# A change to a kernel

A Trainium2 kernel in raw Bass. Each change is traced through the code before it is run; then its result is given, and at the end why.

## The inputs

From the reference program:

~~~python
D_MODEL = 1024
BATCH = 1
SEQ = 512
DEPTH = 2
HEAD_DIM = 64
ROPE_THETA = 10000.0
NORM_EPS = 1e-6
BLOCK = 128
A_HEADS = 6
IDX_HEADS = 8
IDX_DIM = 64
TOPK_MAX = 256
B_GROUPS = ((128, 1), (512, 4), (2048, 16))
B_HEADS_PER_GROUP = 4
B_HEADS = B_HEADS_PER_GROUP * len(B_GROUPS)
C_HEADS = 8
C_KV_HEADS = 2
C_WINDOW = 128
N_BRANCHES = 3
D_FF = 4 * D_MODEL
IN_WIDTHS = (A_HEADS * HEAD_DIM, HEAD_DIM, HEAD_DIM,
             IDX_HEADS * IDX_DIM, IDX_DIM, IDX_HEADS,
             B_HEADS * HEAD_DIM, B_HEADS * HEAD_DIM, B_HEADS * HEAD_DIM,
             C_HEADS * HEAD_DIM, C_KV_HEADS * HEAD_DIM, C_KV_HEADS * HEAD_DIM,
             N_BRANCHES * D_MODEL)
IN_WIDTH = sum(IN_WIDTHS)
SB_HEADS = 4
MLA_HEADS = 4
RWKV_HEADS = 8
SB_WIDTH = SB_HEADS * HEAD_DIM
MLA_WIDTH = MLA_HEADS * HEAD_DIM
RWKV_WIDTH = RWKV_HEADS * HEAD_DIM
MIX_WIDTH = SB_WIDTH + MLA_WIDTH + RWKV_WIDTH
MLA_Q_LORA = 192
MLA_KV_LORA = 128
MLA_NOPE_DIM = 64
MLA_ROPE_DIM = 32
def setup_inputs(seed=0):
    out = dict(first_inputs(seed))
    for name, value in second_inputs(seed + 1).items():
        if name != "x":
            out[name + "_2"] = value
    return out
def setup_inputs(seed=0):
    import zlib
    import numpy as np
    out = dict(_drawn_inputs(seed))
    spreads = {}
    factors = {'idx_k_norm': 3.262,
     'sinks': 8.0,
     'mla_q_norm_2': 8.0,
     'mla_kv_norm_2': 8.0,
     'rwkv_w2_2': 3.809,
     'rwkv_a0_2': 6.695,
     'rwkv_gn_g_2': 8.0,
     'rwkv_gn_b_2': 8.0,
     'ffn_conv_b_2': 8.0}
    for name, (base, spread) in spreads.items():
        noise = np.random.default_rng([zlib.crc32(name.encode()), seed]).standard_normal(out[name].shape)
        drawn = base * np.exp(spread * noise) if base else spread * noise
        out[name] = __import__('jax').numpy.asarray(drawn.astype(out[name].dtype))
    for name, factor in factors.items():
        out[name] = (out[name] * factor).astype(out[name].dtype)
    return out
~~~

## The kernel

This version passes the check below. Parts that the changes do not touch are left out, as marked.

~~~python
from contextlib import ExitStack
import numpy as np
import concourse.bass as bass
from concourse import mybir
F32 = mybir.dt.float32
F32R = mybir.dt.float32r
I32 = mybir.dt.int32
ALU = mybir.AluOpType
ACT = mybir.ActivationFunctionType
AX_X = mybir.AxisListType.X
P = 128
L = 512
D = 1024
DC = D // P
TB = L // P
DEPTH = 2
HD = 64
# ... lines 18 to 24 left out
T_IK, T_AQ, T_AK, T_IQ, T_BQ, T_BK, T_CQ, T_CK = 0, 1, 4, 5, 9, 15, 21, 25
N_QK = 27
# ... lines 27 to 34 left out
S1_V = N_PROJ1
# ... lines 36 to 40 left out
P1_ATTN, P1_MLP, P1_IK, P1_SINK, P1_FINAL, P1_NSINK = 0, 8, 16, 17, 25, 40
# ... lines 42 to 45 left out
SB_HEADS, MLA_HEADS = 4, 4
Q_LORA, NOPE, RD = 192, 64, 32
QW = NOPE + RD
PAIRS, CH = 4, 64
# ... lines 50 to 70 left out
    def up(self, instruction, by=1):
        instruction.then_inc(self.sem, by)
        self.n += by
        return self.sem, self.base + self.n
class Banks:
    def __init__(self, start=0, count=8):
        self.fills, self.at, self.next, self.count = [start] * 8, {}, 0, count
    def plan(self, name):
        b = self.next
        self.next = (b + 1) % self.count
        self.fills[b] += 1
        self.at[name] = (b, self.fills[b], 0)
    def plan_body(self, names, times):
        at = []
        before = list(self.fills)
# ... lines 86 to 94 left out
def build(nc, d, debug=False, stop=None):
    ctx = ExitStack()
    with ctx:
# ... lines 98 to 110 left out
        prm = place("prm", 8896, 200)
        small = place("small", 9096, 64)
        ctx.enter_context(nc.sbuf_tensor("fence", [P, ROOM], F32))
        ps = ctx.enter_context(nc.psum_tensor("ps", [P, 8, L], F32))
        SHARED = ("rope_arg", "rope_sin", "squared", "root", "normed", "o_kept", "h_ready", "mixed", "w_hi", "w_lo",
                  "sq_used", "u_hi", "u_lo", "m_hi", "ahead", "ln_out", "spread", "turned", "part_hi", "part_lo", "next_hi",
                  "next_lo", "kept_prm", "u_lo_dve")
# ... lines 118 to 124 stand in the diff
        for turn, names in enumerate((SHARED + EVEN, SHARED + ODD)):
            sems = []
            own = [sem(f"{n}_{turn}") for n in ("act_own", "dve_own", "loaded")]
            sets.append((sems, [sem(f"bank{b}_full_{turn}") for b in range(8)], [sem(f"bank{b}_read_{turn}") for b in range(8)],
                         [sem(f"raw{i}_landed_{turn}") for i in range(4)], {n: sem(f"{n}_{turn}") for n in names}, *own))
        stored = sem("stored")
        sems, full, read, landed, S, act_own, dve_own, loaded = sets[0]
        def close_block():
            nonlocal sems, full, read, landed, S, act_own, dve_own, loaded
            nums = [x.num for x in sems]
            assert sorted(nums) == list(range(min(nums), max(nums) + 1))
            sems, full, read, landed, S, act_own, dve_own, loaded = sets[1 if sems is sets[0][0] else 0]
# ... lines 137 to 139 left out
        blk = cst[:, C1_BLK:C1_BLK + P]
        causal = cst[:, C1_CAUSAL:C1_CAUSAL + P]
        u_hi, u_lo = place("u_hi", 9160, DC, L, dt=F32R), place("u_lo", 13256, DC, L, dt=F32R)
        qk = place("qk", 34488, N_QK, L)
        av, bv = place("av", 48312, TB, HD), place("bv", 48568, TB, 12 * HD)
        cv, iw = place("cv", 51640, TB, 2 * HD), place("iw", 52152, TB, IDX_HEADS)
        cos, sin = place("cos", 52184, L)[:, :], place("sin", 52696, L)[:, :]
        four = place("four", 17352, 4, L)
        swp, ikn, iksq = four[:, 0:2, :], four[:, 2, :], four[:, 3, :]
        rstd = place("rstd", 19400, L)[:, :]
# ... lines 150 to 154 left out
        def weight_room(tag, at, raws, width=2048, split_at=None):
# ... lines 156 to 163 left out
        def fetch_ahead(sy, raw, w, k, width):
            for j in range(2):
                sy.dma_start(raw[:, j, 0:width], w[bass.ds(layer, 1), k + j, :, 0:width].rearrange("a p c -> p (a c)"))\
                  .then_inc(S["ahead"], 16)
            sy.wait_ge(S["ahead"], 32)
# ... lines 169 to 172 left out
        def come_ahead(sy):
            for j in range(2):
                sy.sem_inc(landed[j], 16)
        def bank_to_fill(pe, jobs, name, it=None):
            b, n, per = jobs.at[name]
            if per:
                pe.wait_ge(read[b], it * per + (n - 1))
            elif n > 1:
                pe.wait_ge(read[b], n - 1)
            return b
        def bank_filled(eng, jobs, name, it=None):
# ... lines 184 to 186 left out
        def read_of(jobs, name, it=None):
# ... lines 188 to 220 left out
        def token_inverse(dve, jobs, name, own, roots=1, eps=1e-6):
            b = bank_filled(dve, jobs, name)
            nc.vector.tensor_scalar(token_cols, ps[:, b, 0:2 * TB:2], 1.0 / D, eps, ALU.mult, ALU.add).then_inc(read[b], 1)
            dve.wait_ge(S["root"], roots)
            dve.wait_ge(*own.up(nc.vector.reciprocal(token_cols, token_cols)))
            nc.vector.tensor_copy(flat[:, :, :], token_cols.unsqueeze(2).to_broadcast([P, TB, P])).then_inc(S["spread"], 1)
# ... lines 227 to 241 left out
        def split_normed(act):
            for c in range(DC):
                act.wait_ge(S["normed"], c + 1)
                nc.scalar.activation(u_hi[:, c, :], normed[:, c, :], ACT.Copy).then_inc(S["u_hi"], 1)
        def low_part(eng, ops, c, done):
            eng.wait_ge(S["u_hi"], c + 1)
            ops.tensor_tensor(u_lo[:, c, :], normed[:, c, :], u_hi[:, c, :].bitcast(F32), ALU.subtract).then_inc(done, 1)
        def wait_low(pe, c):
            pe.wait_ge(S["u_lo_dve" if c % 2 else "u_lo"], c // 2 + 1)
        def norm_root(act, jobs, name, r):
            act.wait_ge(*read_of(jobs, name))
            nc.scalar.activation(r, r, ACT.Sqrt).then_inc(S["root"], 1)
# ... lines 254 to 258 left out
        def norm_apply(dve, gain, r, x, dst=None, lo=False):
            for c in range(DC):
                if c >= 4 and dst is None:
                    dve.wait_ge(S["u_lo"], c - 3)
# ... lines 263 to 269 left out
        def split_u_hi(act, x):
            for c in range(DC):
                act.wait_ge(S["normed"], c + 1)
                nc.scalar.activation(u_hi[:, c, :], x[:, c % 4, :], ACT.Copy).then_inc(S["u_hi"], 1)
        def lo_chunk(eng, x, c):
            eng.wait_ge(S["u_hi"], c + 1)
            eng.tensor_tensor(u_lo[:, c, :], x[:, c % 4, :], u_hi[:, c, :].bitcast(F32), ALU.subtract).then_inc(S["u_lo"], 1)
# ... lines 277 to 287 left out
        def product3(out, w_hi, w_lo, x_hi, x_lo, start, stop):
            nc.tensor.matmul(out, w_hi, x_hi, start=start, stop=False)
            nc.tensor.matmul(out, w_hi, x_lo, start=False, stop=False)
            return nc.tensor.matmul(out, w_lo, x_hi, start=False, stop=stop)
        def arriving(pe, tiles):
            for c in range(DC):
                pe.wait_ge(S["u_hi"], c + 1)
                for out, w_hi, w_lo in tiles:
                    nc.tensor.matmul(out, w_hi[:, c, :], u_hi[:, c, :], start=(c == 0), stop=False)
                    nc.tensor.matmul(out, w_lo[:, c, :], u_hi[:, c, :], start=False, stop=False)
                wait_low(pe, c)
                ms = [nc.tensor.matmul(out, w_hi[:, c, :], u_lo[:, c, :], start=False, stop=(c == DC - 1)) for out, w_hi, w_lo in tiles]
            return ms
        def dense_tile(pe, jobs, name, W, k, half, first_wait=None, it=None, x=None, first=0):
            b = bank_to_fill(pe, jobs, name, it)
            x_hi, x_lo = (u_hi, u_lo) if x is None else x
            w_hi, w_lo = (w[:, k % 2, 0:2048].rearrange("p (k c) -> p k c", c=256)[:, :, half * P:(half + 1) * P]
                          for w in W[1:])
            for c in range(DC):
                if first_wait is not None:
                    pe.wait_ge(first_wait, c + 1 + first)
# ... lines 309 to 327 stand in the diff
            nc.vector.tensor_tensor(WA_lo[:, i, :], WA_raw[:, i, :], WA_hi[:, i, :].bitcast(F32), ALU.subtract)\
              .then_inc(S["next_lo"], 1)
        SLABS2 = (10, 2, 3, 6, 7, 4, 5, 8, 9, 0, 1)
        WP_raw, WP_lo = place("raw_p", 17352, 3, 2048), place("w_lo_p", 17352, 3, 2048, dt=F32R)
        WP_hi = place("w_hi_p", 23496, 2, 2048, dt=F32R)
        SWAP_TO, SWAP_AT = 256 - RD, P + 64
        NORM_GAIN, NORM_SHIFT = 48, 56
        def fetch_next2(sy, layer, room):
            sy.wait_ge(S["kept_prm"], 1)
            sy.dma_start(prm[:, 0:N_P2], d["prm2"][layer:layer + 1].rearrange("a p c -> p (a c)")).then_inc(S["ahead"], 16)
            sy.wait_ge(*room)
            for i in range(AHEAD):
                to = WP_raw[:, i, :].rearrange("p (k c) -> p k c", c=256)
                cols = lambda k, at, n: (d["w2"][layer:layer + 1, k, :, 0:2048]
                                         .rearrange("a p (k c) -> p (a k) c", c=256)[:, :, at:at + n])
                if SLABS2[i] == T2_CQ // 2:
                    sy.dma_start(to[:, :, 0:SWAP_TO], cols(T2_CQ // 2, 0, SWAP_TO)).then_inc(S["ahead"], 16)
                    sy.dma_start(to[:, :, SWAP_TO:256], cols(T2_KRS // 2, SWAP_AT, RD)).then_inc(S["ahead"], 16)
                else:
                    sy.dma_start(to, cols(SLABS2[i], 0, 256)).then_inc(S["ahead"], 16)
        def next_hi2(act, i):
            act.wait_ge(S["ahead"], 16 * (AHEAD + 2))
# ... lines 350 to 356 left out
        jobs = Banks()
        jobs.plan("sum")
        with nc.Block() as block:
            @block.sync
            def _(sy):
                sy.dma_start(swp[:, 0, :].bitcast(I32), d["pos"]).then_inc(landed[0], 16)
                sy.dma_start(cst[:, 0:C1_ID], d["cst1"][:, 0:C1_ID]).then_inc(landed[0], 16)
                for c in range(DC):
                    sy.dma_start(h[:, c, :], d["x"][c]).then_inc(loaded, 16)
                sy.dma_start(cst[:, C1_ID:C1_CAUSAL], d["cst1"][:, C1_ID:C1_CAUSAL]).then_inc(landed[1], 16)
                fetch_next(sy, 0)
                sy.dma_start(cst[:, C1_CAUSAL:N_C1], d["cst1"][:, C1_CAUSAL:N_C1]).then_inc(landed[2], 16)
                sy.wait_ge(landed[2], 16)
            @block.tensor
            def _(pe, jobs=jobs):
                b = bank_to_fill(pe, jobs, "sum")
                pe.wait_ge(landed[1], 16)
# ... lines 374 to 379 left out
            def _(dve, jobs=jobs):
                own = Signal(dve_own)
                dve.wait_ge(landed[0], 32)
# ... lines 383 to 390 left out
                for dst, quarter in ((sin, 0.0), (cos, 0.25)):
# ... lines 392 to 401 left out
                    t = own.up(nc.vector.scalar_tensor_tensor(dst, iksq, -c3, dst, ALU.mult, ALU.add))
# ... lines 403 to 407 left out
                for i in range(AHEAD):
                    next_lo(dve, i)
                token_inverse(dve, jobs, "sum", own)
# ... lines 411 to 413 left out
            def _(act, jobs=jobs):
# ... lines 415 to 419 left out
                for c in range(DC):
                    nc.scalar.activation(squares8[:, c, :], h[:, c, :], ACT.Square).then_inc(S["squared"], 1)
                wave(1, cos)
                for i in range(AHEAD):
                    next_hi(act, i)
                token_root(act, jobs, "sum")
# ... lines 426 to 454 stand in the diff
                    pe.wait_ge(S["w_lo"], i - AHEAD + 1)
                elif i >= FULL_LO:
# ... lines 457 to 464 stand in the diff
            def split_a_lo(eng, i, done):
                eng.wait_ge(S["w_hi"], i + 1)
                eng.tensor_tensor(WA_lo[:, i % 4, :], WA_raw[:, i % 4, :], WA_hi[:, i % 3, :].bitcast(F32), ALU.subtract)\
                   .then_inc(done, 1)
            with nc.Block() as block:
                @block.sync
                def _(sy, jobs=jobs):
                    come_ahead(sy)
                    for i, k in list(enumerate(SLABS))[AHEAD:]:
# ... lines 474 to 480 stand in the diff
                        bs = [bank_to_fill(pe, jobs, ("t", t)) for t in ts]
                        tiles = [(ps[:, b, :], *(w.rearrange("p (k c) -> p k c", c=256)[:, :, t % 2 * P:(t % 2 + 1) * P]
                                                 for w in (WA_hi[:, i % 3, :], WA_lo[:, i % 4, :]))) for b, t in zip(bs, ts)]
                        if ts[0] == 0:
                            ms = arriving(pe, tiles)
                        else:
                            out, w_hi, w_lo = tiles[0]
                            ms = [product3(out, w_hi[:, c, :], w_lo[:, c, :], u_hi[:, c, :], u_lo[:, c, :], c == 0, c == DC - 1)
                                  for c in range(DC)][-1:]
# ... lines 490 to 504 stand in the diff
                        for e in range(2):
                            bank = bank_to_fill(pe, jobs, ("index", b, 2 * hp + e))
                            r = slice(HD * e, HD * e + HD)
# ... lines 508 to 530 stand in the diff
                    split_normed(act)
                    for i in range(AHEAD, FULL_LO):
                        split_a_hi(act, jobs, i)
                    def swap(i, src):
                        if i >= 2:
                            act.wait_ge(S["roped"], i - 1)
                        for q in range(4):
                            o = q ^ 1
                            nc.scalar.activation(halves[32 * q:32 * q + 32, i % 2, :], src[32 * o:32 * o + 32, :],
                                                 ACT.Copy).then_inc(S["swapped"], 1)
                    def index(b, hp):
                        for e in range(2):
                            bank = bank_filled(act, jobs, ("index", b, 2 * hp + e))
                            i = IDX_HEADS * (b - 1) + 2 * hp + e
                            if i >= 2:
                                act.wait_ge(S["iscored"], i - 1)
                            nc.scalar.activation(rel[:, e, 0:(b + 1) * P], ps[:, bank, 0:(b + 1) * P], ACT.Relu,
                                                 scale=HD ** -0.5).then_inc(read[bank], 1)
# ... lines 549 to 554 stand in the diff
                                    nc.scalar.activation(bv[:, tb, 256:768], ps[:, b, :], ACT.Copy).then_inc(read[b], 1)
                                else:
                                    at = 256
                                    nc.scalar.activation(bv[:, tb, 0:256], ps[:, b, 0:256], ACT.Copy)
                                    nc.scalar.activation(av[:, tb, :], ps[:, b, at:at + HD], ACT.Copy)
# ... lines 560 to 571 stand in the diff
                                    nc.scalar.activation(iksq, ikn, ACT.Square).then_inc(S["ik_squared"], 1)
# ... lines 573 to 581 stand in the diff
                                if n - 1 in INDEX_AT:
                                    index(*INDEX[INDEX_AT.index(n - 1)])
                            split_a_hi(act, jobs, i + 3)
                @block.gpsimd
                def _(pool):
                    for c in range(0, DC, 2):
                        low_part(pool, nc.gpsimd, c, S["u_lo"])
                    for i in range(FULL_LO, len(SLABS)):
                        split_a_lo(nc.gpsimd, i, S["slab_lo"])
                @block.vector
                def _(dve, jobs=jobs):
                    own = Signal(dve_own)
                    apply_and_low(dve, P1_ATTN)
                    for i in range(AHEAD, FULL_LO):
                        split_a_lo(nc.vector, i, S["w_lo"])
                    b = bank_filled(dve, jobs, ("t", 0))
                    nc.vector.tensor_copy(ikn, ps[:, b, :]).then_inc(read[b], 1)
                    def rope(i, t, src, done):
                        dve.wait_ge(S["swapped"], 4 * (i + 1))
# ... lines 601 to 608 stand in the diff
                    def index(b, hp):
                        w = (b + 1) * P
                        for e in range(2):
                            hd = 2 * hp + e
                            i = IDX_HEADS * (b - 1) + hd
                            dve.wait_ge(*read_of(jobs, ("index", b, hd)))
                            if i == 0:
                                for tb in range(TB):
                                    dve.wait_ge(*read_of(jobs, ("v", 0, tb)))
                            if hd == 0:
                                nc.vector.tensor_scalar(score[:, b - 1, 0:w], rel[:, e, 0:w], iw[:, b, hd:hd + 1], None,
                                                        ALU.mult).then_inc(S["iscored"], 1)
                            else:
                                dve.wait_ge(S["iscored"], i)
                                nc.vector.scalar_tensor_tensor(score[:, b - 1, 0:w], rel[:, e, 0:w], iw[:, b, hd:hd + 1],
                                                               score[:, b - 1, 0:w], ALU.mult, ALU.add).then_inc(S["iscored"], 1)
                        if hp == IDX_HEADS // 2 - 1:
                            dve.wait_ge(S["iscored"], IDX_HEADS * b)
                            dve.wait_ge(*own.up(nc.vector.tensor_tensor(score[:, b - 1, b * P:w], score[:, b - 1, b * P:w],
                                                                        causal, ALU.add)))
                    def topk():
                        for b in range(1, TB):
                            row = score[:, b - 1, 0:(b + 1) * P]
                            for _ in range(TOPK // 8):
                                yield b
                                dve.wait_ge(*own.up(nc.vector.max(out=small[:, 32:40], in_=row)))
                                dve.wait_ge(*own.up(nc.vector.match_replace(out=row, in_to_replace=small[:, 32:40],
                                                                            in_values=row, imm_value=TAKEN)))
                            dve.wait_ge(*own.up(nc.vector.tensor_scalar(row, row, TAKEN / 2, NEG, ALU.is_gt, ALU.mult)))
                    picks = topk()
                    row = next(picks)
                    rope_bank(0, 1)
                    b = bank_filled(dve, jobs, "ik_sum")
# ... lines 642 to 648 stand in the diff
                    rope(1, T_IK, ikn, (dve_own, 1, own.n))
                    for n, t in enumerate(TILES):
                        if n < 2:
                            continue
                        rope_bank(n, t)
                        if n - 1 in INDEX_AT:
                            index(*INDEX[INDEX_AT.index(n - 1)])
                        for _ in range(2 + n % 2):
                            if row is not None and n - 1 >= INDEX_AT[row * IDX_HEADS // 2 - 1]:
                                row = next(picks, None)
                    while row is not None:
                        row = next(picks, None)
            close_block()
            b_units = [("B", j, r) for r in range(TB) for j in range(B_GROUP_HEADS // 2)]
            c_units = [("C", j, b) for b in range(TB) for j in range(C_HEADS // 2)]
            a_units = [("A", j, b) for b in range(TB) for j in range(A_HEADS // 2)]
# ... lines 665 to 704 left out
            with nc.Block() as block:
# ... lines 706 to 713 left out
                def _(pe, jobs=jobs):
                    def logits(k):
                        br, j, b = units[k]
                        w = unit_width(units[k])
                        for part in range(2 if br == "B" else 1):
                            for e in range(2):
                                bank = bank_to_fill(pe, jobs, ("logits", k, part, e))
                                r = half(e)
                                if br == "A":
                                    nc.tensor.matmul(ps[:, bank, 0:w], qk[r, T_AQ + j, b * P:(b + 1) * P],
                                                     qk[r, T_AK, 0:w], start=True, stop=True).then_inc(full[bank], 1)
# ... lines 725 to 731 left out
                                else:
                                    for g in (1, 2):
                                        rows = slice(b, L, TB)
# ... lines 735 to 738 left out
                    def turn(k):
                        x, w = exps(k)
                        n = w // P
                        for part, cs in enumerate(turned(k)):
                            if k in BY_DVE:
                                pe.wait_ge(S["scaled_dve"], 2 * BY_DVE.index(k) + 1 + cs[-1] // n)
# ... lines 745 to 755 left out
                    def values(k):
                        br, j, b = units[k]
                        n = unit_width(units[k]) // P
                        for part in range(len(turned(k))):
                            pe.wait_ge(*read_of(jobs, ("pt", k, part)))
                        bank = bank_to_fill(pe, jobs, ("o", k))
                        for c in range(n):
                            for e in range(2):
                                hd = 2 * j + e
                                if br == "A":
                                    v = av[:, c, :]
                                elif br == "C":
                                    v = cv[:, b + 1 - n + c, hd // 4 * HD:(hd // 4 + 1) * HD]
                                elif c < 4:
                                    v = bv[:, c, hd * HD:(hd + 1) * HD]
                                else:
                                    v = bv[:, b, (4 * (c - 3) + hd) * HD:(4 * (c - 3) + hd + 1) * HD]
                                m = nc.tensor.matmul(ps[half(e), bank, 0:P], v, pt[:, k % 2, (e * n + c) * P:(e * n + c + 1) * P],
                                                     start=(c == 0), stop=(c == n - 1), skip_group_check=True)
                        m.then_inc(full[bank], 1)
# ... lines 776 to 792 left out
                def _(act, jobs=jobs):
                    for s0, s1, s2, s3, s4 in steps():
# ... lines 795 to 808 left out
                        if s2 == len(units) - 4:
                            act.wait_ge(S["ahead"], 32)
# ... lines 811 to 830 left out
                def _(dve, jobs=jobs):
                    own = Signal(dve_own)
                    dve.wait_ge(*own.up(nc.vector.tensor_scalar(prm[:, P1_NSINK:P1_NSINK + C_HEADS],
                                                                prm[:, P1_SINK:P1_SINK + C_HEADS], -1.0, None, ALU.mult)))
                    for s0, s1, s2, s3, s4 in steps():
                        if s0 is not None:
# ... lines 837 to 863 left out
                            elif br == "C":
                                sink = slice(2 * j, 2 * j + 2)
                                dve.wait_ge(*own.up(nc.vector.tensor_tensor(mn, part0, prm[:, P1_NSINK:P1_NSINK + C_HEADS][:, sink],
# ... lines 867 to 900 left out
            m_hi, m_lo = place("m_hi", 26568, DC, L, dt=F32R), place("m_lo", 30664, DC, L, dt=F32R)
# ... lines 902 to 912 left out
            with nc.Block() as block:
                @block.sync
                def _(sy, jobs=jobs):
                    def fetch(k, j):
                        sy.dma_start(WC[0][:, j, :], d["w1"][bass.ds(layer, 1), bass.ds(k, 1)].rearrange("a b p c -> p (a b c)"))\
                          .then_inc(landed[j], 16)
# ... lines 919 to 960 left out
                def _(act, jobs=jobs):
                    act.wait_ge(landed[0], 16)
                    nc.scalar.activation(WC[1][:, 0, FIRST:SLOT], WC[0][:, 0, FIRST:SLOT], ACT.Copy).then_inc(S["w_hi"], 1)
                    act.wait_ge(landed[1], 16)
                    split_w_hi(act, WC, 1, 2, SLOT)
                    with act.Fori(0, DC // 2) as it:
                        for q in range(2):
                            act.wait_ge(S["gated"], it * 2 + (q + 1))
                            for j in range(3):
                                b = bank_filled(act, jobs, ("gate", q, j), it)
                                nc.scalar.activation(gate[:, j, :], ps[:, b, :], ACT.Sigmoid).then_inc(read[b], 1)
                                if j == 1:
                                    act.wait_ge(landed[0], it * 32 + 16 * (q + 2))
                                    split_w_hi(act, WC, 0, None, SLOT)
                            act.wait_ge(S["gated"], it * 2 + (q + 2))
                            nc.scalar.activation(m_hi[:, bass.ds(it * 2 + q, 1), :].rearrange("p a c -> p (a c)"), gtmp[:, 0, :],
                                                 ACT.Copy).then_inc(S["m_hi"], 1)
                            act.wait_ge(landed[1], it * 32 + 16 * (q + 2))
# ... lines 979 to 986 left out
                    for k in range(2, N_WO):
                        act.wait_ge(landed[k % 2], 16 * ((N_MERGE + k) // 2 + 1))
# ... lines 989 to 993 left out
                    act.wait_ge(S["ahead"], 16 * AHEAD)
# ... lines 995 to 1002 left out
                def _(dve, jobs=jobs):
                    dve.sem_inc(S["gated"], 1)
                    dve.sem_inc(S["m_lo"], 1)
# ... lines 1006 to 1009 left out
                    with dve.Fori(0, DC // 2) as it:
                        for q in range(2):
                            for j in range(3):
# ... lines 1013 to 1017 left out
                                if j == 0:
                                    dve.wait_ge(S["m_lo"], it * 2 + (q + 1))
# ... lines 1020 to 1025 left out
                            nc.vector.tensor_tensor(gtmp[:, 0, :], gtmp[:, 0, :], gtmp[:, 2, :], ALU.add).then_inc(S["gated"], 1)
# ... lines 1027 to 1029 left out
                            nc.vector.tensor_tensor(m_lo[:, t, :].rearrange("p a c -> p (a c)"), gtmp[:, 0, :],
                                                    m_hi[:, t, :].rearrange("p a c -> p (a c)").bitcast(F32), ALU.subtract)\
                              .then_inc(S["m_lo"], 1)
# ... lines 1033 to 1053 left out
            def row(t):
# ... lines 1055 to 1060 left out
            with nc.Block() as block:
                @block.sync
                def _(sy, jobs=jobs):
                    def fetch(k, j):
                        sy.dma_start(WF[0][:, j, :], d["w1"][bass.ds(layer, 1), bass.ds(k, 1), :, 0:2048]
                                     .rearrange("a b p c -> p (a b c)")).then_inc(landed[j], 16)
# ... lines 1067 to 1078 left out
                    else:
                        for c in (slice(0, C1_ID), slice(C2_CAUSAL, C2_SIN)):
                            sy.dma_start(cst[:, c], d["cst2"][:, c]).then_inc(loaded, 16)
                        for to, frm in ((slice(0, 96), slice(0, 96)), (slice(96, P), slice(64, 96))):
                            sy.dma_start(cst[to, C2_SIN:N_C2], d["cst2"][frm, C2_SIN:N_C2]).then_inc(loaded, 16)
# ... lines 1084 to 1096 left out
                            dense_tile(pe, jobs, ("up", t), WF, t // 2, t % 2, it=hf)
# ... lines 1098 to 1144 left out
                def _(act, jobs=jobs):
                    act.sem_inc(S["w_hi"], AHEAD)
                    for hf in range(2):
                        def split(k):
                            if AHEAD * (hf == 0) <= k < NS:
                                act.wait_ge(landed[k % 2], hf * (8 * NS) + 16 * (k // 2 + 1))
# ... lines 1151 to 1156 left out
                        for t in range(HF):
# ... lines 1158 to 1161 left out
                            nc.scalar.activation(hid_hi[:, row(t), :], hid[:, t % 2, :], ACT.Copy).then_inc(S["m_hi"], 1)
# ... lines 1163 to 1174 left out
                def _(pool):
                    pool.sem_inc(S["w_lo"], AHEAD)
# ... lines 1177 to 1183 left out
                    if layer == DEPTH - 1:
# ... lines 1185 to 1190 left out
                        nc.gpsimd.tensor_copy(i4[HD:P, :, 0, :], i4[HD:P, :, 1, :]).then_inc(S["k_ready"], 1)
# ... lines 1192 to 1243 left out
        before = place("before", 15304, PAIRS, L)[:, :, :]
# ... lines 1245 to 1252 left out
        def shifted_low(eng, ops, c, done):
            eng.wait_ge(S["ln_out"], c + 1)
            ops.tensor_tensor(u_lo[:, c, :], h[:, c, :], u_hi[:, c, :].bitcast(F32), ALU.subtract).then_inc(done, 1)
        for layer in range(DEPTH):
            SLABS = SLABS2
            TILES = [2 * k + half for k in SLABS for half in range(2) if 2 * k + half != T2_KRS]
            AT = {t: n for n, t in enumerate(TILES)}
            HALF = SLABS.index(T2_KRS // 2)
            of_slab = lambda i: [n for n, t in enumerate(TILES) if t // 2 == SLABS[i]]
# ... lines 1262 to 1281 left out
            def slab_ready(pe, i):
                if i == HALF + 1:
                    pe.wait_ge(S["slab_lo_dve"], 1)
                elif i >= AHEAD:
                    pe.wait_ge(S["slab_lo"], i - 1 - (i > HALF + 1))
            with nc.Block() as block:
                @block.sync
                def _(sy, jobs=jobs):
                    come_ahead(sy)
                    for i, k in list(enumerate((*SLABS, S2_V)))[AHEAD:]:
# ... lines 1292 to 1294 left out
                        sy.dma_start(WP_raw[:, i % 3, :],
                                     d["w2"][bass.ds(layer, 1), k, :, 0:2048].rearrange("a p c -> p (a c)"))\
                          .then_inc(landed[i % 3], 16)
# ... lines 1298 to 1300 left out
                        if i == 3:
                            sy.dma_start(mla_w[:, :], d["w2"][bass.ds(layer, 1), S2_MLA, :, 0:2048].rearrange("a p c -> p (a c)"))\
                              .then_inc(landed[3], 16)
                    sy.wait_ge(landed[3], 16)
                @block.tensor
                def _(pe, jobs=jobs):
                    for n, t in enumerate(TILES):
# ... lines 1308 to 1322 left out
                        if n == SUM_AT[0]:
                            b = bank_to_fill(pe, jobs, "cq_sum")
                            pe.wait_ge(S["mla_squared"], 2)
# ... lines 1326 to 1328 left out
                        if n == SUM_AT[1]:
                            b = bank_to_fill(pe, jobs, "ckv_sum")
                            pe.wait_ge(S["mla_squared"], 3)
# ... lines 1332 to 1342 left out
                        if n in KK_AT:
# ... lines 1344 to 1346 left out
                            nc.tensor.matmul(ps[:, b, :], blk, alpha[:, p, :], start=True, stop=True).then_inc(full[b], 1)
# ... lines 1348 to 1350 left out
                    for tb in range(TB):
                        b = bank_to_fill(pe, jobs, ("v", tb))
                        for c in range(DC):
                            tok = slice(tb * P, (tb + 1) * P)
# ... lines 1355 to 1366 left out
                    act.sem_inc(S["w_hi"], AHEAD)
# ... lines 1368 to 1846 left out
            def chain_pe(pe, jobs, c, what):
# ... lines 1848 to 1864 left out
                tok = slice(c * CH, (c + 1) * CH)
# ... lines 1866 to 1878 left out
            def front_pe(pe, jobs, g, what):
# ... lines 1880 to 1882 left out
                for j in range(2 * PAIRS):
                    c, p = 2 * g + j // PAIRS, j % PAIRS
                    tok = slice(c * CH, (c + 1) * CH)
# ... lines 1886 to 2346 left out
                            dense_tile(pe, jobs, ("up", j), W2, j, 1, it=it)
# ... lines 2348 to 2351 left out
                        dense_tile(pe, jobs, ("up", f"t{j}"), W2, j, 1)
# ... lines 2353 to 2585 left out
def _first_weights(w_in, w_a, w_b, w_c, w_o, w_up, w_down):
    o = W_OFF
    r = lambda name, n, at=0: list(range(o[name] + at, o[name] + at + n))
    qk = (r("ik", 64) * 2 + r("aq", 384) + r("ak", 64) * 2 + r("iq", 512) + r("bq", 768) + r("bk", 768) + r("cq", 512)
# ... lines 2590 to 2627 left out
def _second_weights(w_in, w_uq, w_ukv, w2, a2, g2, w_o, w_up, w_down):
# ... lines 2629 to 2637 left out
    swapped = [QW * hd + c for hd in range(MLA_HEADS) for c in r(0, NOPE) + r(NOPE + RD // 2, RD // 2) + r(NOPE, RD // 2)]
# ... lines 2639 to 2674 left out
def layout(x):
# ... lines 2676 to 2683 left out
    prm = np.zeros((DEPTH, P, N_P1), np.float32)
    for l in range(DEPTH):
        prm[l, :, P1_ATTN:P1_ATTN + 8] = _columns(f("attn_norm")[l])
        prm[l, :, P1_MLP:P1_MLP + 8] = _columns(f("mlp_norm")[l])
        prm[l, :, P1_IK] = np.tile(f("idx_k_norm")[l], 2)
# ... lines 2689 to 2695 left out
    prm = np.zeros((DEPTH, P, N_P2), np.float32)
    for l in range(DEPTH):
        for n, at in (("rwkv_mu", P2_MU), ("rwkv_w0", P2_W0), ("rwkv_a0", P2_A0), ("rwkv_k_k", P2_KK), ("rwkv_k_a", P2_KA),
                      ("rwkv_r_k", P2_RK), ("rwkv_gn_g", P2_GNG), ("rwkv_gn_b", P2_GNB), ("mla_kv_norm", P2_KVN),
                      ("ln1_g", P2_LN1G), ("ln1_b", P2_LN1B), ("ln2_g", P2_LN2G), ("ln2_b", P2_LN2B),
                      ("ffn_conv_w", P2_CW), ("ffn_conv_b", P2_CB)):
# ... lines 2702 to 2720 left out
~~~

## The check

Each version is built for the chip and then run in the instruction-level simulator with its race detector on. The run must end, and the outputs must be finite and agree with the reference within bounds. A version can fail by a data race, a semaphore race, a deadlock, NaN or inf, wrong values, a read of memory that it has not written, or a refusal by the build. The simulator fills memory that was never written with NaN and refuses most reads of bytes that still belong to an earlier tile.

## Change 1, to the kernel above

~~~diff
--- before.py
+++ after.py
@@ -118,7 +118,7 @@
         EVEN = ("row_min", "exped", "den_ready", "scaled", "scaled_dve", "first_hi", "hidden_kept", "slab_used", "relu_kept", "hid_sq", "q_kept",
                 "q_ready", "k_ready", "sb_exp", "sb_abs", "sb_soft", "sb_masked", "sb_arg", "sb_weight", "centered",
                 "shifted", "gelu", "added", "w_sum", "w_mean")
-        ODD = ("swapped", "roped", "ik_squared", "ik_normed", "iscored", "gated", "m_lo", "prm_ready", "mla_squared",
+        ODD = ("v_half", "swapped", "roped", "ik_squared", "ik_normed", "iscored", "gated", "m_lo", "prm_ready", "mla_squared",
                "lora_in", "kk_sq", "kk_root", "sq_plus", "nd_ready", "scaled_in", "state_ready", "lora_landed", "slab_lo", "slab_lo_dve",
                "kept_exp", "factored", "biased", "weighed")
         sets = []
@@ -309,19 +309,37 @@
                 m = product3(ps[:, b, :], w_hi[:, c, :], w_lo[:, c, :], x_hi[:, c, :], x_lo[:, c, :],
                              c == 0, c == DC - 1)
             m.then_inc(full[b], 1)
-        SLABS = (0, S1_V, S1_V + 3, 2, 3, 4, 13, 1, 5, 6, 7, 8, 9, 10, 11, 12, S1_V + 1, S1_V + 2)
+        SLABS = (0, S1_V, S1_V + 3, 2, 3, 4, 12, 1, 5, 6, 7, 8, 9, 10, 11, S1_V + 1, S1_V + 2)
+        SHARED_TILE = {T_IK: T_AK, T_CK: T_CK + 1}
+        V_WIDTH = (2 * 256 - 56, 2 * 256)
         WA_raw, WA_lo = place("raw_a", 19912, 4, 2048), place("w_lo_a", 19912, 4, 2048, dt=F32R)
         WA_hi = place("w_hi_a", 28104, 3, 2048, dt=F32R)
         AHEAD = 2
         squares8 = place("squares8", 13256, DC, L)
-        def w1_slab(layer, k):
-            return d["w1"][layer:layer + 1, k].rearrange("a p c -> p (a c)")
+        def w1_pieces(layer, i):
+            k = SLABS[i]
+            to = WA_raw[:, i % 4, :].rearrange("p (k c) -> p k c", c=256)
+            of = lambda k: d["w1"][layer:layer + 1, k, :, 0:2048].rearrange("a p (k c) -> p (a k) c", c=256)
+            if k >= S1_V:
+                first = i if i % 2 else i - 1
+                to = WA_raw[:, i % 4, :].rearrange("p (k c) -> p k c", c=512)
+                rows = slice((i - first) * DC // 2, (i - first + 1) * DC // 2)
+                return [(to[:, :, 256 * e:256 * (e + 1)], of(SLABS[first + e])[:, rows, :]) for e in range(2)]
+            shared = [(t, o) for t, o in SHARED_TILE.items() if t // 2 == k]
+            if not shared:
+                return [(to, of(k))]
+            t, o = shared[0]
+            a, b = t % 2 * P + HD, o % 2 * P
+            at = [(slice(0, a), k, slice(0, a)), (slice(a, a + HD), o // 2, slice(b, b + HD)), (slice(a + HD, 256), k, slice(a + HD, 256))]
+            return [(to[:, :, x], of(j)[:, :, y]) for x, j, y in at if x.start < x.stop]
+        AHEAD_DMAS = 1 + sum(len(w1_pieces(0, i)) for i in range(AHEAD))
         def fetch_next(sy, layer):
             sy.dma_start(prm[:, 0:N_P1], d["prm1"][layer:layer + 1].rearrange("a p c -> p (a c)")).then_inc(S["ahead"], 16)
             for i in range(AHEAD):
-                sy.dma_start(WA_raw[:, i, :], w1_slab(layer, SLABS[i])[:, 0:2048]).then_inc(S["ahead"], 16)
+                for to, of in w1_pieces(layer, i):
+                    sy.dma_start(to, of).then_inc(S["ahead"], 16)
         def next_hi(act, i):
-            act.wait_ge(S["ahead"], 16 * (AHEAD + 1))
+            act.wait_ge(S["ahead"], 16 * AHEAD_DMAS)
             nc.scalar.activation(WA_hi[:, i, :], WA_raw[:, i, :], ACT.Copy).then_inc(S["next_hi"], 1)
         def next_lo(dve, i):
             dve.wait_ge(S["next_hi"], i + 1)
@@ -426,29 +444,31 @@
         close_block()
         for layer in range(DEPTH):
             VPAIR = [i for i, k in enumerate(SLABS) if k >= S1_V][0::2]
-            TILES = [t for k in SLABS if k < S1_V for t in (2 * k, 2 * k + 1) if t < N_QK]
+            of_slab = lambda k: [t for t in (2 * k, 2 * k + 1) if k < S1_V and t < N_QK and t not in SHARED_TILE.values()]
+            TILES = [t for k in SLABS for t in of_slab(k)]
             INDEX = [(b, hp) for b in range(1, TB) for hp in range(IDX_HEADS // 2)]
-            INDEX_AT = [5 + i for i in range(len(INDEX))]
+            INDEX_AT = [4 + i for i in range(len(INDEX))]
             FULL_LO = 3
             def last_of(i):
                 k = SLABS[i]
-                return ("t", min(2 * k + 1, N_QK - 1)) if k < S1_V else ("v", int(i > VPAIR[0] + 1), TB - 1)
+                return ("t", of_slab(k)[-1]) if k < S1_V else ("v", int(i > VPAIR[0] + 1), TB - 1)
+            def landings(i):
+                return 16 * sum(1 if j < AHEAD else len(w1_pieces(0, j)) for j in range(i % 4, i + 1, 4))
             jobs = Banks(count=6)
             halves = ps[:, 6:8, :]
             for i, k in enumerate(SLABS):
                 if i in VPAIR:
                     for tb in range(TB):
                         jobs.plan(("v", VPAIR.index(i), tb))
-                for t in (2 * k, 2 * k + 1):
-                    if k < S1_V and t < N_QK:
-                        jobs.plan(("t", t))
-                        if t == 1:
-                            jobs.plan("ik_sum")
-                        n = TILES.index(t)
-                        if n in INDEX_AT:
-                            b, hp = INDEX[INDEX_AT.index(n)]
-                            for e in range(2):
-                                jobs.plan(("index", b, 2 * hp + e))
+                    if i == VPAIR[0]:
+                        jobs.plan("ik_sum")
+                for t in of_slab(k):
+                    jobs.plan(("t", t))
+                    n = TILES.index(t)
+                    if n in INDEX_AT:
+                        b, hp = INDEX[INDEX_AT.index(n)]
+                        for e in range(2):
+                            jobs.plan(("index", b, 2 * hp + e))
             rel = four[:, 2:4, :]
             def slab_ready(pe, i):
                 if AHEAD <= i < FULL_LO:
@@ -457,8 +477,10 @@
                     pe.wait_ge(S["slab_lo"], i - FULL_LO + 1)
             def split_a_hi(act, jobs, i):
                 if i < len(SLABS):
-                    act.wait_ge(landed[i % 4], 16 * (i // 4 + 1))
-                    if i >= 3:
+                    act.wait_ge(landed[i % 4], landings(i))
+                    if i - 3 == VPAIR[0]:
+                        act.wait_ge(S["v_half"], 1)
+                    elif i >= 3:
                         b, n, _ = jobs.at[last_of(i - 3)]
                         act.wait_ge(full[b], n)
                     nc.scalar.activation(WA_hi[:, i % 3, :], WA_raw[:, i % 4, :], ACT.Copy).then_inc(S["w_hi"], 1)
@@ -474,7 +496,8 @@
                         if i >= 4:
                             b, n, _ = jobs.at[last_of(i - 4)]
                             sy.wait_ge(full[b], n)
-                        sy.dma_start(WA_raw[:, i % 4, :], w1_slab(layer, k)[:, 0:2048]).then_inc(landed[i % 4], 16)
+                        for to, of in w1_pieces(layer, i):
+                            sy.dma_start(to, of).then_inc(landed[i % 4], 16)
                 @block.tensor
                 def _(pe, jobs=jobs):
                     def tile(i, *ts):
@@ -490,15 +513,25 @@
                         for b, m in zip(bs, ms):
                             m.then_inc(full[b], 1)
                     def values(i, s):
-                        w_hi, w_lo = (w.rearrange("p s (k c) -> p k s c", c=256)
-                                      for w in (WA_hi[:, i % 3:i % 3 + 2, :], WA_lo[:, i % 4:i % 4 + 2, :]))
-                        for tb in range(TB):
-                            b = bank_to_fill(pe, jobs, ("v", s, tb))
-                            tok = slice(tb, L, TB) if s == 1 else slice(tb * P, (tb + 1) * P)
-                            out = ps[:, b, :].rearrange("p (s c) -> p s c", c=256)
-                            for c in range(DC):
-                                m = product3(out, u_hi[:, c, tok], u_lo[:, c, tok], w_hi[:, c], w_lo[:, c], c == 0, c == DC - 1)
-                            m.then_inc(full[b], 1)
+                        for kh in range(2):
+                            slab_ready(pe, i + kh)
+                            w_hi, w_lo = (w.rearrange("p (k c) -> p k c", c=512)[:, :, 0:V_WIDTH[s]]
+                                          for w in (WA_hi[:, (i + kh) % 3, :], WA_lo[:, (i + kh) % 4, :]))
+                            for tb in range(TB):
+                                b = bank_to_fill(pe, jobs, ("v", s, tb)) if kh == 0 else jobs.at["v", s, tb][0]
+                                tok = slice(tb, L, TB) if s == 1 else slice(tb * P, (tb + 1) * P)
+                                for k in range(DC // 2):
+                                    c = kh * DC // 2 + k
+                                    m = product3(ps[:, b, 0:V_WIDTH[s]], u_hi[:, c, tok], u_lo[:, c, tok], w_hi[:, k, :], w_lo[:, k, :],
+                                                 c == 0, c == DC - 1)
+                                if kh == 1:
+                                    m.then_inc(full[b], 1)
+                                elif (s, tb) == (0, TB - 1):
+                                    m.then_inc(S["v_half"], 1)
+                                if (s, kh, tb) == (0, 0, 0):
+                                    b = bank_to_fill(pe, jobs, "ik_sum")
+                                    pe.wait_ge(S["ik_squared"], 1)
+                                    nc.tensor.matmul(ps[:, b, :], blk, iksq, start=True, stop=True).then_inc(full[b], 1)
                     def index(b, hp):
                         if b == 1:
                             pe.wait_ge(S["roped"], 1 + TILES.index(T_IQ + hp))
@@ -508,23 +541,18 @@
                             nc.tensor.matmul(ps[:, bank, 0:(b + 1) * P], qk[r, T_IQ + hp, b * P:(b + 1) * P],
                                              qk[r, T_IK, 0:(b + 1) * P], start=True, stop=True).then_inc(full[bank], 1)
                     for i, k in enumerate(SLABS):
-                        slab_ready(pe, i)
                         if i in VPAIR:
-                            slab_ready(pe, i + 1)
                             values(i, VPAIR.index(i))
-                        for t in (2 * k, 2 * k + 1):
-                            if k < S1_V and t < N_QK:
-                                if t == 0:
-                                    tile(i, 0, 1)
-                                elif t > 1:
-                                    tile(i, t)
-                                if t == 1:
-                                    b = bank_to_fill(pe, jobs, "ik_sum")
-                                    pe.wait_ge(S["ik_squared"], 1)
-                                    nc.tensor.matmul(ps[:, b, :], blk, iksq, start=True, stop=True).then_inc(full[b], 1)
-                                n = TILES.index(t)
-                                if n in INDEX_AT:
-                                    index(*INDEX[INDEX_AT.index(n)])
+                        elif k < S1_V:
+                            slab_ready(pe, i)
+                        for t in of_slab(k):
+                            if t == 0:
+                                tile(i, 0, 1)
+                            elif t > 1:
+                                tile(i, t)
+                            n = TILES.index(t)
+                            if n in INDEX_AT:
+                                index(*INDEX[INDEX_AT.index(n)])
                 @block.scalar
                 def _(act, jobs=jobs):
                     act.sem_inc(S["w_hi"], AHEAD)
@@ -549,6 +577,11 @@
                     for i, k in enumerate(SLABS):
                         if i in VPAIR:
                             s = VPAIR.index(i)
+                            if s == 0:
+                                norm_root(act, jobs, "ik_sum", rstd)
+                                act.wait_ge(S["ik_normed"], 1)
+                                swap(1, ikn)
+                            split_a_hi(act, jobs, i + 3)
                             for tb in range(TB):
                                 b = bank_filled(act, jobs, ("v", s, tb))
                                 if s == 1:
@@ -560,12 +593,9 @@
                                     nc.scalar.activation(cv[:, tb, :], ps[:, b, at + HD:at + 3 * HD], ACT.Copy)
                                     nc.scalar.activation(iw[:, tb, :], ps[:, b, at + 3 * HD:at + 3 * HD + IDX_HEADS], ACT.Copy,
                                                          scale=IDX_HEADS ** -0.5).then_inc(read[b], 1)
-                            split_a_hi(act, jobs, i + 3)
                             split_a_hi(act, jobs, i + 4)
                         elif i - 1 not in VPAIR:
-                            for t in (2 * k, 2 * k + 1):
-                                if t >= N_QK:
-                                    continue
+                            for t in of_slab(k):
                                 n = TILES.index(t)
                                 if n == 0:
                                     act.wait_ge(*read_of(jobs, ("t", 0)))
@@ -573,9 +603,6 @@
                                 elif n == 1:
                                     b = bank_filled(act, jobs, ("t", 1))
                                     swap(0, ps[:, b, :])
-                                    norm_root(act, jobs, "ik_sum", rstd)
-                                    act.wait_ge(S["ik_normed"], 1)
-                                    swap(1, ikn)
                                 else:
                                     b = bank_filled(act, jobs, ("t", t))
                                     swap(n, ps[:, b, :])
@@ -601,8 +628,15 @@
                         nc.vector.tensor_tensor(qk[:, t, :], src, cos, ALU.mult).then_inc(*done[:2])
                         dve.wait_ge(*own.up(nc.vector.tensor_tensor(halves[:, i % 2, :], halves[:, i % 2, :], sin, ALU.mult)))
                         dve.wait_ge(done[0], done[2])
-                        nc.vector.tensor_tensor(qk[:, t, :], qk[:, t, :], halves[:, i % 2, :], ALU.add)\
-                          .then_inc(S["roped"], 1)
+                        if t in SHARED_TILE:
+                            lower, upper = slice(0, HD), slice(HD, P)
+                            for to, row, frm in ((SHARED_TILE[t], upper, upper), (SHARED_TILE[t], lower, upper), (t, upper, lower)):
+                                nc.vector.tensor_tensor(qk[row, to, :], qk[frm, t, :], halves[frm, i % 2, :], ALU.add)
+                            nc.vector.tensor_tensor(qk[lower, t, :], qk[lower, t, :], halves[lower, i % 2, :], ALU.add)\
+                              .then_inc(S["roped"], 1)
+                        else:
+                            nc.vector.tensor_tensor(qk[:, t, :], qk[:, t, :], halves[:, i % 2, :], ALU.add)\
+                              .then_inc(S["roped"], 1)
                     def rope_bank(i, t):
                         b = bank_filled(dve, jobs, ("t", t))
                         rope(i, t, ps[:, b, :], (read[b], 1, jobs.at["t", t][1]))
@@ -642,7 +676,7 @@
                     nc.vector.tensor_scalar(rstd, ps[:, b, :], 1.0 / HD, 1e-6, ALU.mult, ALU.add).then_inc(read[b], 1)
                     dve.wait_ge(S["root"], 1)
                     dve.wait_ge(*own.up(nc.vector.reciprocal(rstd, rstd)))
-                    nc.vector.scalar_tensor_tensor(ikn, ikn, prm[:, P1_IK:P1_IK + 1], rstd, ALU.mult, ALU.mult)\
+                    nc.vector.scalar_tensor_tensor(ikn[0:HD], ikn[0:HD], prm[0:HD, P1_IK:P1_IK + 1], rstd[0:HD], ALU.mult, ALU.mult)\
                       .then_inc(S["ik_normed"], 1)
                     dve.wait_ge(S["ik_normed"], 1)
                     own.n += 1
~~~

### Trace

1. The hunks in order.
 - `ODD` gains `v_half`.
 - `SLABS` shrinks from 18 to 17 entries. `SHARED_TILE = {0: 4, 25: 26}`, `V_WIDTH = (456, 512)`, `w1_pieces` and `AHEAD_DMAS` are new. `next_hi` waits on `16 * AHEAD_DMAS`.
 - `of_slab`, `TILES`, `INDEX_AT`, `last_of`, `landings` and the bank plan change; `ik_sum` is planned after the four `v,0` jobs.
 - `split_a_hi` waits on `landings(i)`, and on `v_half` for slab `VPAIR[0] + 3`.
 - Sync loads in pieces.
 - `values` runs in two K halves over one bank per token block, with `ik_sum` inside.
 - The PE loop, the ScalarE loop, `rope` and the `ik` normalisation change.

2. Slabs. Index 0:k0, 1:V, 2:V+3, 3:2, 4:3, 5:4, 6:12, 7:1, 8:5, 9:6, 10:7, 11:8, 12:9, 13:10, 14:11, 15:V+1, 16:V+2. `[0::2]` of (1,2,15,16) gives VPAIR=[1,15]. Tiles: k0 gives 0,1; k2 gives 5 (4 is shared); k3 6,7; k4 8,9; k12 24,25; k1 2,3; k5 to k11 give 10..23. Tile 26 sat in slab 13, now dropped. TILES = 0,1,5,6,7,8,9,24,25,2,3,10..23, 25 tiles. All T values except 4 and 26 are present.

3. Weight pieces. Slab 0: t=0, o=4, a=64, b=0. Pieces are columns 0:64 of slab 0, 64:128 from slab 2 columns 0:64, then 128:256. The `qk` order `r("ik", 64) * 2`, aq 384, `r("ak") * 2` puts ik duplicates in tile 0 and ak duplicates in tile 4, so tile 0 becomes ik | ak. Slab 12: t=25, a=192, o//2=13, b=0; pieces 0:192 and 192:256 (the third is empty). Tile 25 becomes the lower 64 of tile 25 and of tile 26. Is tile 25 a duplicated kv head 0 and 26 a duplicated head 1? The tail of that expression is left out, but C_KV_HEADS=2 filling T_CK=25,26 with 64-wide heads, and the `rope` outputs below, fit it. `AHEAD_DMAS` = 1+3+2 = 6. `fetch_next` issues exactly 1+3+2. Another wait, `act.wait_ge(S["ahead"], 32)` and `16 * AHEAD`, belong to other blocks using `fetch_ahead`; whether an unseen call of `fetch_next` has its own count is in left-out lines.

4. Value slabs. i=1: first=1, rows 0:4, pieces SLABS[1], SLABS[2] columns 0:256 and 256:512. i=2: first=1, rows 4:8. i=15: first=15; i=16: first=15. The slot viewed as c=512 has k=4, each 4x256. Source `of(...)[:, rows, :]` is [128,4,256]. This matches K-halves. The nested lambda parameter shadows k, harmless. `AHEAD` covers i=1, and its raw slot holds both column halves of chunks 0..3.

5. Landing counts. Slot 0: i=0 counts 1 (come_ahead adds 16), 4:1, 8:1, 12:1, 16:2. Slot 1: 1:1, 5:1, 9, 13. Slot 2: 2:2, so 32; 6:2, so 64; 10:1; 14:1. Slot 3: 3:1, 7:1, 11:1, 15:2. Slab 6 (k12) has two pieces as counted. Partial sums: can two in-flight slabs share one semaphore? Slab i+4 is issued only after `full` of `last_of(i)`, which follows consumption of i, so the target for i is met first.

6. Who frees raw slots? Sync i=4 waits `last_of(0)` = ("t",1), full. i=5 waits `last_of(1)`: `int(1 > 2)`=0, ("v",0,3). i=6 the same for slab 2. i=7 waits last_of(3)=("t",5). The `WA_lo` buffer overlays raw at the same address 19912, so the lo part of slab i occupies the raw slot until PE finishes; the full waits cover it. Slab 1's bank finish comes after kh=1, later than needed and safe.

7. `split_a_hi`. i=3: last_of(0) full. i=4: `4-3 == 1`, waits `v_half` 1. WA_hi slot 1 is slab 1's hi, read at kh=0 for all tb. `m.then_inc(S["v_half"])` fires at the last product of (kh 0, tb 3); the skill on TensorE says matmuls complete in program order, so all kh=0 reads are finished. i=5: i-3=2, ("v",0,3) full. i=16: i-3=13; i=15: 12. i=17+ is skipped by the length test. `v_half` is read once per block set; ODD is reset as the other names are.

8. ScalarE issue order: split(2) occurs before the loop (AHEAD..FULL_LO). n=0 loop: i=0 handles tiles 0 and 1, then `split_a_hi(3)`. i=1: `norm_root`, `ik_normed`, `swap(1)`, split 4, then the v reads, then split 5. i=2 skipped since i-1 in VPAIR. i=3: tile 5, split 6. i=15: split 18 skipped. All of 3..16 are covered once. Cycle check: split 4 waits v_half, which PE reaches after tb=3 of kh 0. PE needs banks for v0..v3 and ik_sum. Bank order with count 6: t0:0, t1:1, v0:2, v1:3, v2:4, v3:5, ik_sum:0, t5:1. PE at (0,0,0) fills v0, then ik_sum into bank 0, whose second fill needs the DVE copy `ikn` out of t0: read. It then waits `ik_squared`, which ScalarE sets at n==0. Fine. v1..v3 need banks 3,4,5, free.

9. A PSUM group left open in banks 2..5 over the two halves: kh=0 starts with `c == 0`, kh=1 continues c=4..7, stop at 7. Each bank holds one group, and the interleaved ik_sum uses bank 0, so no `first_mm` clears another. `ps[:, b, 0:456]` is read at 0:256, then 256:320, 320:448, 448:456: exactly 456 columns. Width fits one bank. Even width too.

10. Order of plan against issue. Plan order: v0..v3, ik_sum; issue order: v0, ik_sum, v1.. Since banks are fixed by plan, only bank 0 and 2..5 differ, each with its own fill count. t0 (fill 1), ik_sum (fill 2) on bank 0. Good. read counts: t0's `ikn` copy incs bank 0 once; but `then_inc(*done[:2])` for rope 1 uses dve_own. ik_sum read incs by `tensor_scalar`. Single increment each.

11. DVE order. ikn copy, squares on ScalarE, `next(picks)` returns at the first yield, `rope_bank(0, 1)`, ik_sum, reciprocal, ikn update, `rope(1, T_IK, ...)`. Does rope_bank(0,1) need swap(0), issued by ScalarE before norm_root? Yes, it precedes. swap(1) then follows `ik_normed`. No wait cycle: PE's tile-bank needs come after. `swap(i)` waits `roped >= i-1` for i>=2: swap(2) waits roped 1. At the top, `own.n += 1` with rope's `(dve_own, 1, own.n)` remains.

12. Roped increments and their meaning. rope index i for tile 0 is 1, for 1 is 0; one increment per rope. In the shared case, four DVE adds run, only the last increments. The skill page on DVE states the DRAIN does not make a same-engine read-after-write safe, so are the earlier three ordered? Queues are strict FIFO for ScalarE/VectorE, and the increment fires on completion of the last; readers on PE wait only on `roped`. Whether the race detector accepts that in-order completion is the base's convention, for instance ScalarE's `bv`, `av`, `cv`, `iw` copies with a single increment on the last. It does.

13. Hazards inside the four adds. t=0: write qk[64:128, 4] from qk[64:128, 0] + halves[64:128]; write qk[0:64, 4] from the upper; then write qk[64:128, 0] from qk[0:64, 0] + halves lower; then qk[0:64, 0] in place. Third overwrites upper of t, read by the first two (write after read, in order on one queue). Fourth overwrites the lower in place, read by the third. The order of values is right: upper is consumed before overwrite. Are these write-after-read pairs flagged? `halves` in place and `qk` writes without waits between a reader and a later writer on one engine, such as rope's first mult then the halves mult, are unrelated. An example of an unwaited WAR in passing code: `nc.vector.tensor_scalar` reading `rel[:, e]` then nothing. In order streaming, a later instruction reads and writes after the former has read; the Trainium skill records only read-after-write as stale. The third write starts after the second's input stream has begun, and a writer behind in the FIFO cannot overtake it.

14. Operand partitions: SBUF input `qk[frm]` and PSUM input `halves[frm]` start together at 64 or 0, so only one SBUF tensor input; output at another quadrant is allowed. At most one PSUM input holds. For the rope on `halves`, bank 6+i%2.

15. The `ikn[0:HD]` update: the upper half holds raw ak, untouched by the norm, as wanted. `blk` sums squares per 64 block; the upper rstd is unused, finite. `dve_own` read of ikn for the update uses prm[0:64]. swap(1, ikn) reads all 128 partitions; ScalarE waits `ik_normed`, and the copy into upper ikn by DVE preceded it. The iksq square overlaps nothing new. In the swap, quarters 64..127 exchange with each other, correct for ak rope. `cos` and `sin` repeat per 64, as the duplicated tile demanded.

16. Index use. INDEX has 12 entries, INDEX_AT = 4..15. n=4 is tile 7; hp=0 needs T_IQ=5 at n=2; hp=1 tile 6 n=3; hp=2 tile 7 n=4 at n=5; hp=3 tile 8 at n=6. PE waits roped 1+TILES.index: 3,4,5,6. Index at n=4 on PE follows tile 7, wait roped 3; ScalarE's index is run at n-1=4 i.e. during n=5, and DVE likewise. With t9 and slab 6 next: PE at n=6 waits roped 6 (tile 8, n=5), issued by DVE in its n=5 turn: rope_bank(5) then index(4). rope 5 needs only swap(5) by ScalarE, which then does index 0. Fine. At n=7, b=2 begins.

17. qk[T_IK] is wanted lower and upper both normed, roped ik: third and fourth writes give that; roped count 3 covers ropes 0, 1, 2. `iw` for index is read after `("v",0,tb)`, done earlier now. DVE picks threshold: `n - 1 >= INDEX_AT[row*4 - 1]`: row 1 → 7, row 2 → 11, row 3 → 15. Row 1 complete after index at n-1=7 is run earlier in the same turn. Good.

18. PE bank use late: index planned after each t in both. Second values: slab 15, after n=24, `fills` fine; slab_ready(15), (16) in `values`; `slab_lo` = i-2 =14, pool makes 3..16 =14. For slab 1, i<AHEAD: slab_ready is silent, u_lo complete after tile(0). slab 2: `w_lo` 1, DVE. DVE makes it after apply_and_low, before ikn. WA_hi slot for 16: split(16) waits last_of(13).

19. Does ScalarE split 5 wait ("v",0,3) fill while PE needs anything beyond? PE kh=1 needs only slab 2. split 16 occurs in i=13's turn. Split 15 at i=12. Fine. Attention reads qk 4 and 26 in the next block, both fully written through `roped`.

20. The riskiest access is the third shared add overwriting rows the second still streams; the in-order VectorE queue closes it. No certain fault was found, with residual risk in the unwaited adds and left-out weight ordering. The forecast is a pass.

Verdict before the run: it passes the check (chance of passing: 77 in 100).

### Result

The version failed with a data race.

~~~text
RaceCondition: Single-core race (core 0)
WRITE(qk_55) without proper synchronization with prior op READ(qk_55) which is DVE instruction #48, but this WRITE is only synchronized with DVE instructions through #46.
Prior Instruction I-1583 : DVE TensorTensor out=[dt.float32@qk_55_set+2048:[[13824, 64], [1, 512]]] in=[dt.float32@qk_55_set+884736:[[13824, 64], [1, 512]], dt.float32@ps_set+265728:[[4096, 64], [1, 512]]] op=AluOpType.add 
Current Instruction I-1584 : DVE TensorTensor out=[dt.float32@qk_55_set+884736:[[13824, 64], [1, 512]]] in=[dt.float32@qk_55_set:[[13824, 64], [1, 512]], dt.float32@ps_set+3584:[[4096, 64], [1, 512]]] op=AluOpType.add 
~~~

## Trying a fix

Steps 13 and 20 name this access, then dismiss it as closed by queue order. I-1583, #48, reads `qk[64:128]` of tile 0 for `SHARED_TILE`'s second add; I-1584, the third, writes those rows while synchronized only through #46. The fourth likewise overwrites the third's lower input. Completion waits between adds are needed.

~~~diff
--- before.py
+++ after.py
@@ -632,5 +632,6 @@
                             lower, upper = slice(0, HD), slice(HD, P)
                             for to, row, frm in ((SHARED_TILE[t], upper, upper), (SHARED_TILE[t], lower, upper), (t, upper, lower)):
-                                nc.vector.tensor_tensor(qk[row, to, :], qk[frm, t, :], halves[frm, i % 2, :], ALU.add)
+                                dve.wait_ge(*own.up(nc.vector.tensor_tensor(qk[row, to, :], qk[frm, t, :],
+                                                                            halves[frm, i % 2, :], ALU.add)))
                             nc.vector.tensor_tensor(qk[lower, t, :], qk[lower, t, :], halves[lower, i % 2, :], ALU.add)\
                               .then_inc(S["roped"], 1)
~~~

Each of the first three adds now raises `dve_own` and is waited for, so the upper rows are read before the third write and the lower rows before the fourth. Tile 25 takes the same path. The count stays sound: `rope(1, T_IK, ...)` passes its `own.n` before these increments and waits for it before the adds. No cycle arises. Remaining risk is a fault hidden later, in the value halves, the weight columns or a left-out wait on `ahead`. Chance of passing: 80 in 100.

The patched version passed the check.

The run confirms that completion waits between the shared adds remove the race and that no other fault stops the check; the patched version was not run on a chip. The waits after the second and third adds cure it. The wait after the first is more order than needed, since the second's completion covers it. No part of the change is given up.

## Why change 1 failed

The rule that decides the case comes from the message: the checker does not accept queue order for a write after a read on one Vector queue. Before the change, one full-tile add in `rope` read and wrote the same rows of `qk` in place, so no second add could overwrite its input.

No run reported the pair of the third and fourth adds; the printed lines show it.

On a chip, the Vector page's held-instruction model says an instruction starts only after all earlier ones finish when its start quadrant differs from the last. The third add's SBUF input moves from quadrant 2 to 0, and the fourth's output from 2 to 0, so both are held. By that model (not run) only the checker objects.

The trace in hindsight. Step 13 went wrong. It found the exact pair and asked whether it is flagged, then closed it with "a writer behind in the FIFO cannot overtake it". That is an argument about the engine, not about what the race detector accepts. Finding only read-after-write recorded as stale was treated as clearance for write-after-read. Its example from passing code, the read of `rel[:, e]`, is not an unwaited overwrite: that read increments `iscored`, and ScalarE waits on `S["iscored"]` before it writes `rel` again.

Step 12 rested on "the base's convention", citing the `bv`, `av`, `cv`, `iw` copies. Those show at most that one increment on the last copy covers the earlier ones for a reader that waits on it. They write separate buffers and never overwrite what a neighbour reads, so they say nothing about this pair. Step 20 then repeated step 13's argument when it wrote that the in-order queue "closes it".

The printed `rope` showed the contrast. Its `halves` multiply is wrapped in `dve.wait_ge(*own.up(...))`, and `dve.wait_ge(done[0], done[2])` stands before the final add, while the new loop has neither between a read and its overwrite.

Step 16 also misplaced the index calls. With `INDEX_AT` = 4..15, `hp` = 1, 2, 3 fall at n = 5, 6, 7, and b = 2 begins at n = 8. The `roped` waits 3 to 6 still hold.

To carry over. List each pair of Vector instructions where a later one overwrites what an earlier one reads, as when one in-place instruction is split into several that move rows within a tile. Require a completion wait or an explicit drain between the two, because this race detector does not count queue order. One wait may serve several pairs.
